# A change to a kernel

A Trainium2 kernel in raw Bass. Each change is traced through the code before it is run; then its result is given, and at the end why.

## The inputs

From the reference program:

~~~python
D_MODEL = 1024
BATCH = 1
SEQ = 512
DEPTH = 2
GRID_W = 64
CTX_LEN = 256
HEAD_DIM = 64
N_HEADS_A = 8
N_KV_A = 2
N_HEADS_B = 8
N_HEADS_C = 8
N_KV_C = 2
MIX_WIDTH = HEAD_DIM * (N_HEADS_A + N_HEADS_B + N_HEADS_C)
Q_BLOCK = 128
NB_ROWS = 8
NB_COLS = 16
WINDOW = 128
ROPE_THETA = 10000.0
EPS = 1e-6
IN_SIZES = (
    N_HEADS_A * HEAD_DIM, N_KV_A * HEAD_DIM, N_KV_A * HEAD_DIM,
    N_HEADS_B * HEAD_DIM, N_HEADS_B * HEAD_DIM, N_HEADS_B * HEAD_DIM,
    N_HEADS_C * HEAD_DIM, N_KV_C * HEAD_DIM, N_KV_C * HEAD_DIM,
    MIX_WIDTH,
)
IN_WIDTH = sum(IN_SIZES)
N_EVEN = (DEPTH + 1) // 2
N_ODD = DEPTH // 2
RNN_WIDTH = D_MODEL // 2
LRU_HEADS = 8
LRU_HEAD_DIM = RNN_WIDTH // LRU_HEADS
LRU_CONV = 4
LRU_C = 8.0
LRU_A_MIN = 0.9
LRU_A_MAX = 0.999
HYENA_WIDTH = D_MODEL // 2
HYENA_ORDER = 2
HYENA_SHORT_CONV = 3
FILTER_EMB = 33
FILTER_HIDDEN = 64
HYENA_DECAY_TARGET = 1e-2
HYENA_FAST_PCT = 0.3
HYENA_SLOW_PCT = 1.5
HYENA_SHIFT = 0.05
CONF_KERNEL = 31
N_MOD = 6
def setup_inputs(seed=0):
    out = dict(first_inputs(seed))
    for name, value in second_inputs(seed + 1).items():
        if name != "x":
            out[name + "_2"] = value
    return out
def setup_inputs(seed=0):
    import zlib
    import numpy as np
    out = dict(_drawn_inputs(seed))
    spreads = {}
    factors = {'q_norm_a': 8.0,
     'k_norm_a': 8.0,
     'rpb_b': 8.0,
     'sink_c': 8.0,
     'conv_a_b_2': 3.457,
     'lru_br_2': 64.0,
     'lru_bi_2': 38.52,
     'conv_b_b_2': 7.634,
     'cf_b1_2': 8.0,
     'cf_dw_b_2': 8.0,
     'cf_ln_g_2': 2.8,
     'cf_ln_b_2': 33.04,
     'cf_b2_2': 24.26,
     'norm2_g_2': 2.72}
    for name, (base, spread) in spreads.items():
        noise = np.random.default_rng([zlib.crc32(name.encode()), seed]).standard_normal(out[name].shape)
        drawn = base * np.exp(spread * noise) if base else spread * noise
        out[name] = __import__('jax').numpy.asarray(drawn.astype(out[name].dtype))
    for name, factor in factors.items():
        out[name] = (out[name] * factor).astype(out[name].dtype)
    return out
~~~

## The kernel

This version passes the check below. Parts that the changes do not touch are left out, as marked.

~~~python
import numpy as np
import concourse.bass as bass
from concourse import mybir
from contextlib import ExitStack
P = 128
D = 1024
KT = D // P
N = 512
NC = 256
NA = N + NC
TT = N // P
DEPTH = 2
HD = 64
GRID_W = 64
ROWS = N // GRID_W
N_EXPERTS = 16
CAP = 2 * N // N_EXPERTS
EPS = 1e-6
RING = 6
# ... lines 20 to 25 stand in the diff
VECTORS = [("norm_w", 16), ("final_norm_w", 8), ("norm1_g", 16), ("norm2_g", 16), ("final_g", 8),
           ("qn", 2), ("kn", 2), ("sink", 16), ("mod_b", 288), ("cvec", 32), ("conv_a_w", 16),
           ("conv_a_b", 4), ("lru_br", 8), ("lru_bi", 8), ("lru_lam", 8), ("conv_b_w", 36),
           ("conv_b_b", 12), ("filt_b1", 1), ("filt_b2", 1), ("filt_f0", 1), ("filt_f1", 1),
           ("filt_bias", 8), ("cf_b1", 16), ("cf_dw_w", (2 * TAPS + 1) * 8), ("cf_dw_b", 8),
           ("cf_ln_g", 8), ("cf_ln_b", 8), ("cf_b2", 8), ("iota", CAP), ("kscale", 4)]
NV = sum(n for _, n in VECTORS)
# ... lines 33 to 39 left out
NK = sum(n for _, n in CONSTS)
# ... lines 41 to 92 left out
def unit_order():
    first = [("ada", 0, u) for u in range(12)]
    mods = {1: [("ada", 1, u) for u in range(12)], 2: [("w_mod", 0, u) for u in range(24)],
            3: [("w_mod", 1, u) for u in range(24)]}
    for layer in range(DEPTH):
        u = 0
        for item in schedule(layer)[1]:
            if item[0] in ("k", "q"):
                first.append(("w_in", layer, u))
                u += 1
# ... lines 103 to 109 stand in the diff
    return first, second
class Count:
    def __init__(self):
        self.big = self.pt = 0
        self.seen = {}
# ... lines 115 to 117 left out
    def next(self, name, k=1):
        self.seen[name] = self.seen.get(name, 0) + k
        return self.value(self.seen[name], self.per.get(name, 0))
    def next_big(self):
        self.big += 1
        return self.big - 1
# ... lines 124 to 126 left out
    def fills(self, k):
        return self.value(k + 1, self.per.get("big", 0))
    def over(self, k):
        return self.value(k // 2 + 1, self.per.get("big", 0) // 2)
# ... lines 131 to 148 left out
def build(nc, A):
    F = mybir.dt.float32
# ... lines 151 to 157 left out
    with ExitStack() as ctx:
# ... lines 159 to 164 left out
        HT = sb("HT", [P, KT, NA])
# ... lines 166 to 171 left out
        RS = sb("RS", [P, NA])
# ... lines 173 to 175 left out
        BIG = [pb(f"BIG{s}", [P, 1024]) for s in range(2)]
# ... lines 177 to 182 left out
        def vec(name, a, n=1):
            return VEC[:, VOFF[name] + a:VOFF[name] + a + n]
# ... lines 185 to 203 left out
        at = Arena()
        U = at(12, NA)
        Q = at(2, NA)
        K = at(2, NA)
# ... lines 208 to 210 left out
        SG = at(2, NA)
        PROB = at(2, NA + 1)
        PTS = at(2, NA)
        RB = at(2, HD)
        BIAS = at(BIAS_SLOTS, 16 * HD)
# ... lines 216 to 240 stand in the diff
        FSMALL = RS[:, 0:640]
        HARG, HRND = const("cos"), const("sin")
        HID = sine_net
        hyena_slots = [(len(first_units) - 4 - len(HYENA_UNITS) + x) % RING for x in range(len(HYENA_UNITS))]
        FILT_W3 = W[:, hyena_slots[0], :]
# ... lines 246 to 248 left out
        HTF = HT[:, :, :].rearrange("p a b -> p (a b)")
        FS, FD, UT = (HTF[:, x * 2048:(x + 1) * 2048].rearrange("p (a b) -> p a b", b=N) for x in range(3))
        at = Arena()
# ... lines 252 to 255 left out
        at = Arena()
# ... lines 257 to 271 left out
        def sem(name):
            return ctx.enter_context(nc.semaphore(name))
# ... lines 274 to 277 left out
        unit_used = sem("unit_used")
        big_filled = sem("big_filled")
        big_free = [sem("big_free0"), sem("big_free1")]
# ... lines 281 to 300 left out
        act_chain = sem("act_chain")
        dve_chain = sem("dve_chain")
        pads_ready = sem("pads_ready")
        xa_ready = sem("xa_ready")
        hy_ready = sem("hy_ready")
        lam_exp = sem("lam_exp")
        decay_ready = sem("decay_ready")
        lru_gates = sem("lru_gates")
# ... lines 309 to 315 stand in the diff
        sin_ready = sem("sin_ready")
        filt_ready = sem("filt_ready")
        spec_ready = sem("spec_ready")
        glu_sig = sem("glu_sig")
        dw_base = sem("dw_base")
# ... lines 321 to 349 left out
        def _(sp):
            sp.dma_start(CONST[:, :], A["consts"]).then_inc(consts_loaded, 16)
            sp.dma_start(VEC[:, :], A["vecs"]).then_inc(consts_loaded, 16)
            def load(n, src):
                if n >= RING:
                    sp.wait_ge(unit_used, n - RING + 1)
                sp.dma_start(W[:, n % RING, :], src).then_inc(unit_loaded[n % RING], 16)
            def stream(base, source, count, start):
                done = start
                rounds = (count - done) // RING
                with sp.Fori(0, rounds) as i:
                    for s in range(RING):
                        n = base + done + s
                        sp.wait_ge(unit_used, i * RING + (n - RING + 1))
# ... lines 364 to 368 left out
            def experts(layer, base):
                srcs = [A[w][layer].rearrange("e (q k p) n -> (e q) p k n", k=2, p=P)
                        for w in ("exp_w1", "exp_w3", "exp_w2")]
                with sp.Fori(0, MOE_PAIRS) as i:
                    for s in range(MOE_UNITS):
                        which, q, expert = s // 8, s % 8 // 2, s % 2
                        n = base + s
                        sp.wait_ge(unit_used, i * MOE_UNITS + (n - RING + 1))
# ... lines 377 to 388 left out
            for k in range(KT):
                sp.wait_ge(out_ready, k + 1)
                sp.dma_start(A["out"][:, k, :], HT[:, k, 0:N]).then_inc(out_stored, 16)
            sp.wait_ge(out_stored, 16 * KT)
        @block.gpsimd
        def _(pool):
# ... lines 395 to 404 left out
            pool.dma_start(FSMALL, A["filt_small"]).then_inc(hyena_loaded, 16)
# ... lines 406 to 409 left out
        def _(pe):
            me = Count()
            unit = {"n": 0, "open": 0}
            def mm(out, lhsT, rhs, start, stop):
                ins = pe.matmul(out, lhsT, rhs, start=start, stop=stop)
                if unit["open"]:
                    assert not (start and stop)
                    ins.then_inc(unit_used, unit["open"])
                    unit["open"] = 0
                return ins
            def next_unit():
                n = unit["n"]
                unit["n"] += 1
                per = 16 * MOE_UNITS // RING
                pe.wait_ge(unit_loaded[n % RING], me.value(16 * (n // RING + 1), per))
                return W[:, n % RING, :]
            def unit_done():
                unit["open"] += 1
# ... lines 428 to 479 left out
            def attention(layer):
# ... lines 481 to 487 left out
                for what, x in order:
# ... lines 489 to 515 left out
                    elif what == "g":
                        project(w, slice(P, 2 * P), HT, nq)
                        unit_done()
# ... lines 519 to 594 left out
                        pe.wait_ge(sums_inverted, me.next("sums_inverted"))
                        pe.matmul(OP[:, P:2 * P], RB.rearrange("p h d -> p (h d)"), const("ident"),
                                  start=True, stop=True).then_inc(o_filled, 1)
                pe.wait_ge(y_ready, y_before[layer] + len(steps) // 2)
                for m in range(KT):
# ... lines 600 to 641 stand in the diff
                pe.wait_ge(sin_ready, me.next("sin_ready"))
                for o in range(2):
                    for t in range(TT):
                        k_use = me.next_big()
                        if k_use >= 2:
                            pe.wait_ge(big_free[k_use % 2], me.over(k_use - 2))
                        for way in range(2):
                            c = (o * 2 + way) * 512
                            ins = pe.matmul(BIG[k_use % 2][:, way * N:way * N + N], HID[0:65, t * P:t * P + P],
                                            FILT_W3[0:65, c:c + 512], start=True, stop=True)
                            if way == 0 and unit["open"]:
                                ins.then_inc(unit_used, unit["open"])
                                unit["open"] = 0
# ... lines 655 to 671 left out
                    if o == 0:
                        pe.wait_ge(hy_ready, 12)
                    else:
                        pe.wait_ge(big_free[conv_use % 2], me.over(conv_use))
                    for half in range(2):
# ... lines 677 to 679 left out
                        for t in range(2):
                            for c in range(4):
                                tok = (2 * half + t) * P
                                last = pe.transpose(BIG[k_use % 2][:, t * N + c * P:t * N + c * P + P],
                                                    HY[:, c, tok:tok + P], const("ident"))
# ... lines 685 to 714 left out
                for _ in HYENA_UNITS:
                    unit_done()
                pe.wait_ge(big_free[conv_use % 2], me.over(conv_use))
                pe.wait_ge(big_free[(conv_use - 1) % 2], me.over(conv_use - 1))
                for u in range(4):
                    w = next_unit().rearrange("p (k n) -> p k n", k=KT)
                    for half in range(2):
# ... lines 722 to 757 left out
            def experts(layer):
# ... lines 759 to 808 left out
                with pe.Fori(0, MOE_PAIRS) as i:
# ... lines 810 to 829 left out
                    for t in range(TT):
                        ins = pe.transpose(PT[:, t * P:t * P + P],
                                           GONEH[:, t, :, :].rearrange("p a b -> p (a b)"), const("ident"))
                        if t == 0:
                            ins.then_inc(unit_used, unit["open"])
# ... lines 835 to 852 left out
                    for m2 in range(4):
# ... lines 854 to 856 left out
                        for half in range(2):
# ... lines 858 to 860 left out
                            if m == 0:
                                last.then_inc(unit_used, unit["open"])
# ... lines 863 to 886 left out
        def _(act):
            me = Count()
            def norm(n, updates, shift):
                for k in range(KT):
                    if updates:
                        act.wait_ge(big_free[updates[k] % 2], me.over(updates[k]))
                    act.activation(HT[:, k, 0:n], XC[:, k, 0:n], ACT.Square).then_inc(squares, 1)
                k_use = me.next_big()
                act.wait_ge(big_filled, me.fills(k_use))
# ... lines 896 to 898 left out
                act.activation(RS[:, 0:n], RS[:, 0:n], ACT.Exp, scale=-0.5).then_inc(rs_ready, 1)
                if shift is None:
                    return
                for k in range(KT):
                    act.wait_ge(h_scaled, me.next("h_scaled"))
                    ins = act.activation(HT[:, k, 0:N], HT[:, k, 0:N], ACT.Identity, bias=shift(k, 0))
                    if n > N:
                        ins = act.activation(HT[:, k, N:n], HT[:, k, N:n], ACT.Identity, bias=shift(k, 1))
                    ins.then_inc(h_ready, 1)
            def attention(layer):
# ... lines 909 to 912 left out
                for what, x in order:
                    if what == "mod_rows":
                        mod_rows()
                    elif what in ("k", "q"):
# ... lines 917 to 921 left out
                        act.wait_ge(big_filled, me.fills(k_use))
                        dst = K[:, kv % 2, 0:n] if what == "k" else Q[:, x % 2, 0:n]
                        scale = HD ** -0.5 if what == "q" and kind != "A" else 1.0
                        act.activation(dst, BIG[k_use % 2][:, 0:n], ACT.Copy, scale=scale)\
                            .then_inc(big_free[k_use % 2], 1)
                        raw = (k_use, dst, n)
# ... lines 928 to 932 left out
                    elif what == "g":
                        k_use = me.next_big()
                        act.wait_ge(big_filled, me.fills(k_use))
                        act.activation(GATE_T[:, 0:nq], BIG[k_use % 2][:, 0:nq], ACT.Tanh, scale=0.5)\
                            .then_inc(gate_tanh, 1)
                    elif what.startswith("norm_"):
                        n = NA if what == "norm_k" else nq
                        k_use = me.next_big()
                        act.wait_ge(big_filled, me.fills(k_use))
                        scale, bias = (1.0 / HD, 0) if what == "norm_k" else (1.0, 1)
                        act.activation(SQT[:, 0:n], BIG[k_use % 2][:, 0:n], ACT.Ln, bias=EPSC[:, bias:bias + 1],
                                       scale=scale).then_inc(big_free[k_use % 2], 1)
                        act.wait_ge(big_free[k_use % 2], me.over(k_use))
                        act.activation(SQT[:, 0:n], SQT[:, 0:n], ACT.Exp, scale=-0.5).then_inc(qk_rs, 1)
# ... lines 947 to 957 left out
                    elif what == "E":
# ... lines 959 to 962 left out
                        act.activation(PROB[:, x % 2, 0:b - a], BIG[k_use % 2][:, a:b], ACT.Exp,
                                       bias=STAT[:, x % 4:x % 4 + 1],
                                       accum_out=STAT[:, 4 + x % 4:5 + x % 4]).then_inc(big_free[k_use % 2], 1)
                    elif what == "T":
# ... lines 967 to 970 left out
                        act.activation(PTS[:, x % 2, 0:w], PT[:, 0:w], ACT.Copy).then_inc(pt_free, 1)
# ... lines 972 to 976 left out
            def mod_rows():
                k_use = me.next_big()
                act.wait_ge(big_filled, me.fills(k_use))
# ... lines 980 to 982 left out
                act.activation(RS[:, :], BIG[k_use % 2][:, 0:NA], ACT.Copy).then_inc(big_free[k_use % 2], 1)
            mod_waits = [False]
            def square(raw):
                k_use, dst, n = raw
                act.wait_ge(big_free[k_use % 2], me.over(k_use))
# ... lines 988 to 993 stand in the diff
                    act.activation(XAR[:, t, 1:1 + N], BIG[k_use % 2][:, 0:N], ACT.Copy)
                    act.activation(CXR[:, t, 1:1 + NC], BIG[k_use % 2][:, N:NA], ACT.Copy)\
                        .then_inc(big_free[k_use % 2], 1)
                for t in range(4):
                    k_use = me.next_big()
# ... lines 999 to 1043 stand in the diff
                        k_use = me.next_big()
                        act.wait_ge(big_filled, me.fills(k_use))
                        for part in range(2):
                            ins = act.activation(KF[:, part * 4 + f, :], BIG[k_use % 2][:, part * N:part * N + N],
                                                 ACT.Copy, scale=vec("kscale", f))
                        ins.then_inc(big_free[k_use % 2], 1)
                    for half in range(2):
                        k_use = me.next_big()
                        act.wait_ge(big_filled, me.fills(k_use))
                        act.activation(UT[:, 2 * half:2 * half + 2, :],
                                       BIG[k_use % 2][:, :].rearrange("p (a b) -> p a b", b=N), ACT.Copy)\
# ... lines 1055 to 1059 left out
            def conformer():
                for j in range(KT):
                    k_use = me.next_big()
                    act.wait_ge(big_filled, me.fills(k_use))
                    act.activation(CSIG[:, j % 2, :], BIG[k_use % 2][:, N:1024], ACT.Sigmoid,
                                   bias=vec("cf_b1", KT + j)).then_inc(glu_sig, 1)
                    act.wait_ge(big_free[k_use % 2], me.over(k_use))
                    act.activation(CY[:, j, :], CU[:, j, :], ACT.Identity, bias=vec("cf_dw_b", j),
                                   scale=vec("cf_dw_w", TAPS * KT + j)).then_inc(dw_base, 1)
                mean_use = me.big
                me.big += 1
                for k in range(KT):
# ... lines 1072 to 1075 left out
                    act.activation(HT[:, k, 0:N], CY[:, k, :], ACT.Square).then_inc(squares, 1)
                k_use = me.next_big()
                act.wait_ge(big_filled, me.fills(k_use))
                act.activation(RS[:, 0:N], BIG[k_use % 2][:, 0:N], ACT.Ln, bias=EPSC[:, 0:1], scale=1.0 / D)\
                    .then_inc(big_free[k_use % 2], 1)
                act.wait_ge(big_free[k_use % 2], me.over(k_use))
                act.activation(RS[:, 0:N], RS[:, 0:N], ACT.Exp, scale=-0.5).then_inc(rs_ready, 1)
                for k in range(KT):
                    act.wait_ge(ln_scaled, me.next("ln_scaled"))
                    act.activation(CU[:, k, :], CY[:, k, :], ACT.Silu, bias=vec("cf_ln_b", k)).then_inc(h_ready, 1)
                uses = list(range(me.big, me.big + KT))
                for k in range(KT):
# ... lines 1088 to 1090 left out
                    act.wait_ge(big_filled, me.fills(k_use))
                    act.activation(CFT[:, k % 2, :], BIG[k_use % 2][:, 0:N], ACT.Identity,
                                   bias=vec("cf_b2", k)).then_inc(cf_add, 1)
                return uses
            def experts(layer):
                act.wait_ge(pt_free, me.pt_over(me.pt))
                act.activation(PROBS, PROBS, ACT.Exp).then_inc(logits_exp, 1)
                for t in range(TT):
                    k_use = me.next_big()
                    act.wait_ge(big_filled, me.fills(k_use))
                    act.activation(HTOK[:, t, :], BIG[k_use % 2][:, :], ACT.Copy).then_inc(big_free[k_use % 2], 1)
                me.pt += 3
                def gathered():
                    k_use = me.next_big()
                    act.wait_ge(big_filled, me.fills(k_use))
                    act.activation(XS.rearrange("p a b -> p (a b)"), BIG[k_use % 2][:, :], ACT.Copy)\
                        .then_inc(big_free[k_use % 2], 1)
                gathered()
                with act.Fori(0, MOE_PAIRS) as i:
# ... lines 1110 to 1112 left out
                    act.wait_ge(big_filled, me.fills(k_use))
# ... lines 1114 to 1118 left out
                    act.activation(HXT.rearrange("p a b -> p (a b)"), PT[:, :], ACT.Copy).then_inc(pt_free, 1)
                    k_use = me.next_big()
                    act.wait_ge(big_filled, me.fills(k_use))
                    act.activation(YK, BIG[k_use % 2][:, :], ACT.Copy).then_inc(big_free[k_use % 2], 1)
# ... lines 1123 to 1126 left out
            act.activation(CCS[:, 0:32], vec("cvec", 0, 32), ACT.Silu).then_inc(cvec_ready, 1)
# ... lines 1128 to 1150 left out
        def _(dve):
            me = Count()
            def link(ins):
                ins.then_inc(dve_chain, 1)
                dve.wait_ge(dve_chain, me.next("dve_chain"))
# ... lines 1156 to 1175 left out
            def add_gated(n, gates):
                for m in range(KT):
                    k_use = me.next_big()
                    dve.wait_ge(big_filled, me.fills(k_use))
# ... lines 1180 to 1184 left out
            def attention(layer):
# ... lines 1186 to 1189 left out
                for what, x in order:
# ... lines 1191 to 1197 left out
                    elif what == "v":
                        k_use = me.next_big()
                        dve.wait_ge(big_filled, me.fills(k_use))
                        dve.tensor_copy(V[:, kv % 2, :, :].rearrange("p a b -> p (a b)"),
                                        BIG[k_use % 2][:, 0:NA]).then_inc(big_free[k_use % 2], 1)
                    elif what == "g":
                        k_use = me.next_big()
                        dve.wait_ge(big_filled, me.fills(k_use))
                        dve.wait_ge(gate_tanh, me.next("gate_tanh"))
                        dve.scalar_tensor_tensor(SG[:, x % 2, 0:nq], GATE_T[:, 0:nq], 1.0,
                                                 BIG[k_use % 2][:, 0:nq], ALU.add, ALU.mult)\
                            .then_inc(big_free[k_use % 2], 1)
                    elif what.startswith("norm_"):
                        me.big += 1
                        dve.wait_ge(qk_rs, me.next("qk_rs"))
                        dst, n, w = (K[:, kv % 2, :], NA, "kn") if what == "norm_k" else (Q[:, x % 2, :], nq, "qn")
                        dve.scalar_tensor_tensor(dst[:, 0:n], dst[:, 0:n], vec(w, layer), SQT[:, 0:n],
                                                 ALU.mult, ALU.mult).then_inc(qk_normed, 1)
                        dve.wait_ge(qk_normed, me.next("qk_normed"))
                    elif what.startswith("rope_"):
                        dst = K[:, kv % 2, 0:N] if what == "rope_k" else Q[:, x % 2, 0:N]
                        k_use = me.next_big()
                        dve.wait_ge(big_filled, me.fills(k_use))
                        dve.tensor_tensor(ROPE_T, BIG[k_use % 2][:, 0:N], const("sin"), ALU.mult)\
                            .then_inc(big_free[k_use % 2], 1)
                        link(dve.tensor_tensor(dst, dst, const("cos"), ALU.mult))
                        dve.wait_ge(big_free[k_use % 2], me.over(k_use))
                        dve.tensor_tensor(dst, dst, ROPE_T, ALU.add).then_inc(qk_roped, 1)
                    elif what == "S":
# ... lines 1227 to 1229 left out
                        dve.wait_ge(big_filled, me.fills(k_use))
                        out = BIG[k_use % 2]
                        if kind == "B" and t < TT:
# ... lines 1233 to 1236 left out
                            ins = dve.tensor_tensor(out[:, 0:N], out[:, 0:N], BIAS[:, head % BIAS_SLOTS, a:a + N], ALU.add)
# ... lines 1238 to 1242 left out
                        if kind == "C":
                            a, b = score_span(kind, t)
                            if t < TT:
                                if t > 0:
                                    link(dve.tensor_tensor(out[:, a:a + P], out[:, a:a + P], const("mprev"), ALU.add))
                                if t < TT - 1:
                                    link(dve.tensor_tensor(out[:, N - P:N], out[:, N - P:N], const("mnext"), ALU.add))
                            head = j + 4 * h
                            link(dve.tensor_copy(out[:, NA:NA + 1], vec("sink", 8 * layer + head)))
# ... lines 1252 to 1272 left out
            def convolve(dst, raw, n, taps, weight, bias):
                link(dve.tensor_scalar(dst, raw[:, 0:n], weight(0), bias, ALU.mult, ALU.add))
                for j in range(1, taps):
                    ins = dve.scalar_tensor_tensor(dst, raw[:, j:j + n], weight(j), dst, ALU.mult, ALU.add)
                    if j < taps - 1:
                        link(ins)
                return ins
            def even_layer():
                for t in range(4):
                    k_use = me.next_big()
                    dve.wait_ge(big_filled, me.fills(k_use))
                    dve.wait_ge(big_free[(me.big - 1) % 2], me.over(me.big - 1))
                    link(convolve(XAC[:, t, :], XAR[:, t, :], N, 4, lambda j: vec("conv_a_w", j * 4 + t),
                                  vec("conv_a_b", t)))
# ... lines 1287 to 1318 stand in the diff
                link(dve.reciprocal(s, q))
                link(dve.tensor_tensor(s, s, e, ALU.mult))
                link(dve.tensor_tensor(s2, s, s, ALU.mult))
                link(dve.tensor_scalar(q, s2, 1.0 / 15, None, ALU.mult))
                for odd in (13, 11, 9, 7, 5, 3):
                    link(dve.scalar_tensor_tensor(q, q, 1.0 / odd, s2, ALU.add, ALU.mult))
                link(dve.scalar_tensor_tensor(q, q, 1.0, s, ALU.add, ALU.mult))
                link(dve.tensor_scalar(s2, vec("lru_lam", 0, 8), -1.0, 0.0, ALU.mult, ALU.max))
# ... lines 1327 to 1356 stand in the diff
                                                         ALU.mult, ALU.add)
                        else:
                            link(dve.tensor_tensor_scan(h[:, NA - 1:N - 1:-1], a[:, NA - 1:N - 1:-1],
# ... lines 1360 to 1370 stand in the diff
                        k_use = me.next_big()
                        dve.wait_ge(big_filled, me.fills(k_use))
                        out = BIG[k_use % 2]
                        fwd, bwd = FS[:, t, :], KF[:, t, :]
                        link(dve.tensor_tensor(fwd, out[:, 0:N], WIN[:, t, :], ALU.mult))
# ... lines 1376 to 1381 left out
                        dve.tensor_tensor(fwd, fwd, bwd, ALU.add).then_inc(filt_ready, 1)
# ... lines 1383 to 1387 left out
                    for f in range(4):
                        k_use = me.next_big()
                        dve.wait_ge(big_filled, me.fills(k_use))
# ... lines 1391 to 1404 left out
                        dve.tensor_tensor(zs, zs, t1, ALU.add).then_inc(spec_ready, 1)
                        dve.wait_ge(spec_ready, me.next("spec_ready"))
                    for c in range(4):
                        k_use = me.next_big()
                        dve.wait_ge(big_filled, me.fills(k_use))
                        u = HY[:, c, :]
                        link(dve.scalar_tensor_tensor(u, u, vec("filt_bias", o * 4 + c), BIG[k_use % 2][:, 0:N],
                                                      ALU.mult, ALU.add))
                        dve.tensor_tensor(u, u, HY[:, 4 * (o + 1) + c, :], ALU.mult)\
                            .then_inc(big_free[k_use % 2], 1)
                add_gated(N, lambda m, c: mod(2, 2, m, c))
            def conformer():
                for j in range(KT):
                    k_use = me.next_big()
                    dve.wait_ge(big_filled, me.fills(k_use))
                    dve.wait_ge(glu_sig, me.next("glu_sig"))
                    dve.scalar_tensor_tensor(CU[:, j, :], BIG[k_use % 2][:, 0:N], vec("cf_b1", j),
                                             CSIG[:, j % 2, :], ALU.add, ALU.mult).then_inc(big_free[k_use % 2], 1)
                    dve.wait_ge(dw_base, me.next("dw_base"))
                    shifts = [s for s in range(-TAPS, TAPS + 1) if s]
                    for s in shifts:
                        lo, hi = max(0, -s) * GRID_W, (ROWS - max(0, s)) * GRID_W
                        ins = dve.scalar_tensor_tensor(CY[:, j, lo:hi], CU[:, j, lo + s * GRID_W:hi + s * GRID_W],
                                                       vec("cf_dw_w", (s + TAPS) * KT + j), CY[:, j, lo:hi],
                                                       ALU.mult, ALU.add)
# ... lines 1430 to 1435 left out
                dve.wait_ge(big_filled, me.fills(k_use))
                for k in range(KT):
                    ins = dve.scalar_tensor_tensor(CY[:, k, :], BIG[k_use % 2][:, 0:N], -1.0 / D, CY[:, k, :],
                                                   ALU.mult, ALU.add)
# ... lines 1440 to 1443 left out
                for k in range(KT):
                    dve.scalar_tensor_tensor(CY[:, k, :], CY[:, k, :], vec("cf_ln_g", k), RS[:, 0:N],
                                             ALU.mult, ALU.mult).then_inc(ln_scaled, 1)
                for m in range(KT):
# ... lines 1448 to 1450 left out
                    dve.scalar_tensor_tensor(XC[:, m, 0:N], CFT[:, m % 2, :], mod(3, 2, m, 0), XC[:, m, 0:N],
                                             ALU.mult, ALU.add).then_inc(big_free[k_use % 2], 1)
            def experts(layer):
# ... lines 1454 to 1479 left out
                dve.tensor_scalar(slot, slot, -1.0, None, ALU.add).then_inc(slots_ready, 1)
# ... lines 1481 to 1494 left out
                with dve.Fori(0, MOE_PAIRS) as i:
# ... lines 1496 to 1504 left out
                    dve.wait_ge(big_filled, me.fills(k_use))
# ... lines 1506 to 1510 left out
                    for m2 in range(4):
                        k_use = me.next_big()
                        dve.wait_ge(big_filled, me.fills(k_use))
# ... lines 1514 to 1529 left out
            norm(N, vec("final_norm_w", 0, 8), None, None, XC, None).then_inc(block_done, 1)
# ... lines 1531 to 1536 left out
            dve.memset(HYR[:, :, N + 1:N + 4], 0.0).then_inc(pads_ready, 1)
# ... lines 1538 to 1550 left out
def constants():
# ... lines 1552 to 1555 left out
    half = HD // 2
# ... lines 1557 to 1595 left out
def lay_out(x):
# ... lines 1597 to 1603 left out
    vec = {
# ... lines 1605 to 1621 left out
        vec[name] = np.zeros((P, 1), f32)
# ... lines 1623 to 1630 left out
    def unit(w):
# ... lines 1632 to 1698 left out
    first, second = unit_order()
# ... lines 1700 to 1734 left out
~~~

## The check

Each version is built for the chip and then run in the instruction-level simulator with its race detector on. The run must end, and the outputs must be finite and agree with the reference within bounds. A version can fail by a data race, a semaphore race, a deadlock, NaN or inf, wrong values, a read of memory that it has not written, or a refusal by the build. The simulator fills memory that was never written with NaN and refuses most reads of bytes that still belong to an earlier tile. The race detector takes semaphore waits and drains, with what follows from them, as order. Queue order serves between TensorE's matmuls and transposes, except in the row-tile case below; on another engine it does not order a compute instruction's write after an earlier compute instruction's read, whatever the distance. It also counts as data races, when nothing orders them, two engines on one PSUM bank and 32-partition quadrant, reads included; two matmuls from different row tiles of one tiling mode into one bank and quadrant; and two Pool instructions in which different Q7 cores both read or both write the same 16 partitions, the cores being counted from each operand's start partition. A wait on an engine's compute instruction covers its earlier compute instructions. Most reads of SBUF or PSUM bytes last written under another tensor's name are refused, padding included.

## Change 1, to the kernel above

~~~diff
--- before.py
+++ after.py
@@ -20,6 +20,7 @@
 UNIT = 2048
 MASKED = -1e30
 PAIRS = [("B", j) for j in range(4)] + [("A", j) for j in range(4)] + [("C", j) for j in range(4)]
+LRU_BEFORE = [0, 3, 5, 8]
 HYENA_UNITS = ["filt_w3", "window", "dft_cos", "dft_sin", "dft_edge"]
 TAPS = ROWS - 1
 NF = N
@@ -103,7 +104,7 @@
             elif item[0] == "mod_rows":
                 first += [mods[item[1]].pop(0) for _ in range(MOD_UNITS)]
         first += [("w_out", layer, m) for m in range(KT)]
-    first += [("w_in_2", 0, u) for u in range(10)] + [("lru", 0, 0)]
+    first += [("w_in_2", 0, u) for u in range(4)] + [("lru", 0, 0)] + [("w_in_2", 0, u) for u in range(4, 10)]
     first += [(table, 0, 0) for table in HYENA_UNITS]
     first += [("w_out_2", 0, u) for u in range(4)]
     second = [("cf_w1", 0, u) for u in range(8)] + [("cf_w2", 0, u) for u in range(4)]
@@ -216,25 +217,21 @@
         ROPE_T = at(N)
         at = Arena()
         HY = at(12, N)
-        YA = at(4, N)
+        XAC = at(4, N)
+        YA = XAC
         lru_start = at.at
         GATE = at(4, N)
-        XAC = at(4, N)
         CXC = at(4, NC)
-        IX = at(8, NA)
-        raw_start = at.at
-        XAR = at(4, N + 4)
-        CXR = at(4, NC + 4)
-        HYR = at(2, N + 4)
-        raw_end = at.at
-        at.at = raw_start
+        LR = at(2, NA)
+        IX = at(2, NA)
         LA = at(2, NA)
         LT = at(NA)
         LH = at(2, NA)
         SPT = at(8, 8)
-        at.at = max(at.at, raw_end)
+        XAR = at(4, N + 4)
+        CXR = at(4, NC + 4)
+        HYR = at(2, N + 4)
         sine_net = at(N)
-        LR = HT[:, :, :]
         at.at = lru_start
         KF = at(8, N)
         ZF = at(8, N)
@@ -309,7 +306,6 @@
         lru_a = sem("lru_a")
         lru_v = sem("lru_v")
         lru_sqrt = sem("lru_sqrt")
-        lru_scanned = sem("lru_scanned")
         lru_done = sem("lru_done")
         hyena_loaded = sem("hyena_loaded")
         sin_arg = sem("sin_arg")
@@ -600,42 +596,45 @@
                     w = next_unit()[:, 0:12 * P].rearrange("p (k n) -> p k n", k=12)
                     project(w, slice(0, P), U, nq, 12)
                     unit_done()
+            def lru_gates_of(t, w):
+                pe.wait_ge(xa_ready, me.next("xa_ready"))
+                for d in range(2):
+                    for g in range(2):
+                        k_use = me.next_big()
+                        pe.wait_ge(big_free[k_use % 2], me.over(k_use - 2))
+                        lhsT = w[:, (g * 2 + d) * 4 + t, :]
+                        out = BIG[k_use % 2]
+                        pe.matmul(out[:, 0:N], lhsT, XAC[:, t, :], start=True, stop=True)
+                        pe.matmul(out[:, N:NA], lhsT, CXC[:, t, :], start=True, stop=True)\
+                            .then_inc(big_filled, 1)
             def even_layer():
+                lru_weights = None
                 for u in range(10):
+                    if u == 4:
+                        lru_weights = next_unit().rearrange("p (g n) -> p g n", n=P)
                     w = next_unit().rearrange("p (k n) -> p k n", k=KT)
                     for half in range(2):
+                        y = 2 * (u - 4) + half
+                        if y in (0, 6):
+                            if y == 0:
+                                pe.wait_ge(hyena_loaded, me.next("hyena_loaded", 16))
+                                lhsT, rhs = FSMALL[0:33, 0:64], FSMALL[0:33, 128:640]
+                            else:
+                                pe.wait_ge(sin_ready, me.next("sin_ready"))
+                                lhsT, rhs = FSMALL[0:64, 64:128], HID[0:64, :]
+                            k_use = me.next_big()
+                            pe.wait_ge(big_free[k_use % 2], me.over(k_use - 2))
+                            pe.matmul(BIG[k_use % 2][0:64, 0:N], lhsT, rhs, start=True, stop=True)\
+                                .then_inc(big_filled, 1)
+                        if y in LRU_BEFORE:
+                            lru_gates_of(LRU_BEFORE.index(y), lru_weights)
+                            if y == LRU_BEFORE[-1]:
+                                for _ in range(u - 3):
+                                    unit_done()
                         project(w, slice(half * P, half * P + P), HT, NA if u < 2 else N,
                                 follow=u == 0 and half == 0)
-                    unit_done()
-                    if u == 3:
-                        pe.wait_ge(hyena_loaded, me.next("hyena_loaded", 16))
-                        k_use = me.next_big()
-                        pe.wait_ge(big_free[k_use % 2], me.over(k_use - 2))
-                        pe.matmul(BIG[k_use % 2][0:64, 0:N], FSMALL[0:33, 0:64], FSMALL[0:33, 128:640],
-                                  start=True, stop=True).then_inc(big_filled, 1)
-                    if u == 6:
-                        pe.wait_ge(sin_ready, me.next("sin_ready"))
-                        k_use = me.next_big()
-                        pe.wait_ge(big_free[k_use % 2], me.over(k_use - 2))
-                        pe.matmul(BIG[k_use % 2][0:64, 0:N], FSMALL[0:64, 64:128], HID[0:64, :],
-                                  start=True, stop=True).then_inc(big_filled, 1)
-                w = next_unit().rearrange("p (g n) -> p g n", n=P)
-                pe.wait_ge(xa_ready, me.next("xa_ready", 4))
-                for t in range(4):
-                    for d in range(2):
-                        for g in range(2):
-                            k_use = me.next_big()
-                            if k_use >= 2:
-                                pe.wait_ge(big_free[k_use % 2], me.over(k_use - 2))
-                            lhsT = w[:, (g * 2 + d) * 4 + t, :]
-                            out = BIG[k_use % 2]
-                            ins = pe.matmul(out[:, 0:N], lhsT, XAC[:, t, :], start=True, stop=True)
-                            if unit["open"]:
-                                ins.then_inc(unit_used, unit["open"])
-                                unit["open"] = 0
-                            pe.matmul(out[:, N:NA], lhsT, CXC[:, t, :], start=True, stop=True)\
-                                .then_inc(big_filled, 1)
-                unit_done()
+                    if u < 4 or y > LRU_BEFORE[-1]:
+                        unit_done()
                 assert unit["n"] % RING == hyena_slots[0]
                 for _ in HYENA_UNITS:
                     next_unit()
@@ -988,6 +987,9 @@
                 act.activation(SQT[:, 0:n], dst, ACT.Square).then_inc(qk_squared, 1)
             def even_layer():
                 act.wait_ge(pads_ready, me.next("pads_ready"))
+                act.activation(SPT[:, 0, :], vec("lru_lam", 0, 8), ACT.Abs).then_inc(act_chain, 1)
+                act.wait_ge(act_chain, me.next("act_chain"))
+                act.activation(SPT[:, 1, :], SPT[:, 0, :], ACT.Exp, scale=-1.0).then_inc(lam_exp, 1)
                 for t in range(4):
                     k_use = me.next_big()
                     act.wait_ge(big_filled, me.fills(k_use))
@@ -999,45 +1001,44 @@
                     act.wait_ge(big_filled, me.fills(k_use))
                     act.activation(GATE[:, t, :], BIG[k_use % 2][:, 0:N], ACT.Gelu_apprx_tanh)\
                         .then_inc(big_free[k_use % 2], 1)
-                for t in range(12):
-                    if t == 0 or t == 6:
-                        me.big += 1
-                    if t == 4 or t == 10:
-                        act.wait_ge(sin_arg, me.next("sin_arg"))
-                        act.activation(HID[0:64, :], HARG[0:64, :], ACT.Sin).then_inc(sin_ready, 1)
-                    if t >= 2:
-                        act.wait_ge(hy_ready, t - 1)
-                    k_use = me.next_big()
-                    act.wait_ge(big_filled, me.fills(k_use))
-                    act.activation(HYR[:, t % 2, 1:1 + N], BIG[k_use % 2][:, 0:N], ACT.Copy)\
-                        .then_inc(big_free[k_use % 2], 1)
-                act.wait_ge(hy_ready, 12)
-                act.activation(SPT[:, 0, :], vec("lru_lam", 0, 8), ACT.Abs).then_inc(act_chain, 1)
-                act.wait_ge(act_chain, me.next("act_chain"))
-                act.activation(SPT[:, 1, :], SPT[:, 0, :], ACT.Exp, scale=-1.0).then_inc(lam_exp, 1)
-                first = me.big
-                for t in range(4):
+                def lru_gates_and_decay(t):
+                    if t > 0:
+                        act.wait_ge(lru_done, t)
+                    else:
+                        act.wait_ge(decay_ready, me.next("decay_ready"))
                     for d in range(2):
                         for g, (dst, name) in enumerate(((LR, "lru_br"), (IX, "lru_bi"))):
                             k_use = me.next_big()
                             act.wait_ge(big_filled, me.fills(k_use))
-                            act.activation(dst[:, d * 4 + t, :], BIG[k_use % 2][:, 0:NA], ACT.Sigmoid,
+                            act.activation(dst[:, d, :], BIG[k_use % 2][:, 0:NA], ACT.Sigmoid,
                                            bias=vec(name, d * 4 + t)).then_inc(big_free[k_use % 2], 1)
-                act.wait_ge(decay_ready, me.next("decay_ready"))
-                act.wait_ge(big_free[(me.big - 2) % 2], me.over(me.big - 2))
-                for t in range(4):
-                    for d in range(2):
-                        n = 2 * t + d
-                        s = d * 4 + t
-                        if n >= 2:
-                            act.wait_ge(lru_scanned, n - 1)
-                        act.activation(LA[:, n % 2, :], LR[:, s, :], ACT.Exp, scale=SPT[:, 7, s:s + 1])
-                        act.activation(LR[:, s, :], LR[:, s, :], ACT.Tanh, scale=SPT[:, 6, s:s + 1])\
-                            .then_inc(lru_a, 1)
                     for d in range(2):
                         s = d * 4 + t
+                        k_use = me.big - 4 + 2 * d
+                        act.wait_ge(big_free[k_use % 2], me.over(k_use))
+                        act.activation(LA[:, d, :], LR[:, d, :], ACT.Exp, scale=SPT[:, 7, s:s + 1])
+                        act.activation(LR[:, d, :], LR[:, d, :], ACT.Tanh, scale=SPT[:, 6, s:s + 1])\
+                            .then_inc(lru_a, 1)
+                def lru_roots():
+                    for d in range(2):
                         act.wait_ge(lru_v, me.next("lru_v"))
-                        act.activation(LR[:, s, :], LR[:, s, :], ACT.Sqrt).then_inc(lru_sqrt, 1)
+                        act.activation(LR[:, d, :], LR[:, d, :], ACT.Sqrt).then_inc(lru_sqrt, 1)
+                for t in range(12):
+                    if t == 0 or t == 6:
+                        me.big += 1
+                    if t in LRU_BEFORE:
+                        lru_gates_and_decay(LRU_BEFORE.index(t))
+                    if t >= 2:
+                        act.wait_ge(hy_ready, t - 1)
+                    k_use = me.next_big()
+                    act.wait_ge(big_filled, me.fills(k_use))
+                    act.activation(HYR[:, t % 2, 1:1 + N], BIG[k_use % 2][:, 0:N], ACT.Copy)\
+                        .then_inc(big_free[k_use % 2], 1)
+                    if t in LRU_BEFORE:
+                        lru_roots()
+                    if t == 1 or t == 7:
+                        act.wait_ge(sin_arg, me.next("sin_arg"))
+                        act.activation(HID[0:64, :], HARG[0:64, :], ACT.Sin).then_inc(sin_ready, 1)
                 for o in range(2):
                     me.big += TT
                     for f in range(4):
@@ -1287,32 +1288,6 @@
                     convolve(CXC[:, t, :], CXR[:, t, :], NC, 4, lambda j: vec("conv_a_w", j * 4 + t),
                              vec("conv_a_b", t)).then_inc(xa_ready, 1)
                 me.big += 4
-                link(dve.memset(HID[64:65, :], 1.0))
-                def sine_argument(x):
-                    magic = 1.5 * 2.0 ** 23
-                    two_pi = 2 * np.pi
-                    two_pi_hi = float(np.float32(6.28125))
-                    k_use = me.next_big()
-                    dve.wait_ge(big_filled, me.fills(k_use))
-                    arg, rnd = HARG[0:64, :], HRND[0:64, :]
-                    dve.tensor_scalar(arg, BIG[k_use % 2][0:64, 0:N], vec(f"filt_b{x + 1}", 0)[0:64],
-                                      vec(f"filt_f{x}", 0)[0:64], ALU.add, ALU.mult)\
-                        .then_inc(big_free[k_use % 2], 1)
-                    dve.wait_ge(big_free[k_use % 2], me.over(k_use))
-                    link(dve.tensor_scalar(rnd, arg, 1.0 / two_pi, magic, ALU.mult, ALU.add))
-                    link(dve.tensor_scalar(rnd, rnd, -magic, None, ALU.add))
-                    link(dve.scalar_tensor_tensor(arg, rnd, -two_pi_hi, arg, ALU.mult, ALU.add))
-                    link(dve.scalar_tensor_tensor(arg, rnd, -(two_pi - two_pi_hi), arg, ALU.mult, ALU.add))
-                    pi32 = 3.1415925
-                    dve.tensor_scalar(arg, arg, -pi32, pi32, ALU.max, ALU.min).then_inc(sin_arg, 1)
-                for t in range(12):
-                    if t % 6 == 0:
-                        sine_argument(t // 6)
-                    k_use = me.big
-                    me.big += 1
-                    dve.wait_ge(big_free[k_use % 2], me.over(k_use))
-                    convolve(HY[:, t, :], HYR[:, t % 2, :], N, 3, lambda j: vec("conv_b_w", j * 12 + t),
-                             vec("conv_b_b", t)).then_inc(hy_ready, 1)
                 dve.wait_ge(lam_exp, me.next("lam_exp"))
                 e, s, s2, q = (SPT[:, x, :] for x in (1, 2, 3, 4))
                 link(dve.tensor_scalar(q, e, 2.0, None, ALU.add))
@@ -1327,30 +1302,41 @@
                 link(dve.scalar_tensor_tensor(q, q, 2.0, s2, ALU.mult, ALU.add))
                 link(dve.tensor_scalar(SPT[:, 6, :], q, 8.0, None, ALU.mult))
                 dve.tensor_scalar(SPT[:, 7, :], q, -8.0, None, ALU.mult).then_inc(decay_ready, 1)
-                for t in range(4):
+                link(dve.memset(HID[64:65, :], 1.0))
+                def sine_argument(x):
+                    magic = 1.5 * 2.0 ** 23
+                    two_pi = 2 * np.pi
+                    two_pi_hi = float(np.float32(6.28125))
+                    k_use = me.next_big()
+                    dve.wait_ge(big_filled, me.fills(k_use))
+                    arg, rnd = HARG[0:64, :], HRND[0:64, :]
+                    dve.tensor_scalar(arg, BIG[k_use % 2][0:64, 0:N], vec(f"filt_b{x + 1}", 0)[0:64],
+                                      vec(f"filt_f{x}", 0)[0:64], ALU.add, ALU.mult)\
+                        .then_inc(big_free[k_use % 2], 1)
+                    dve.wait_ge(big_free[k_use % 2], me.over(k_use))
+                    link(dve.tensor_scalar(rnd, arg, 1.0 / two_pi, magic, ALU.mult, ALU.add))
+                    link(dve.tensor_scalar(rnd, rnd, -magic, None, ALU.add))
+                    link(dve.scalar_tensor_tensor(arg, rnd, -two_pi_hi, arg, ALU.mult, ALU.add))
+                    link(dve.scalar_tensor_tensor(arg, rnd, -(two_pi - two_pi_hi), arg, ALU.mult, ALU.add))
+                    pi32 = 3.1415925
+                    dve.tensor_scalar(arg, arg, -pi32, pi32, ALU.max, ALU.min).then_inc(sin_arg, 1)
+                def lru_inputs(t):
                     for d in range(2):
                         me.big += 2
-                        s = d * 4 + t
                         dve.wait_ge(big_free[(me.big - 1) % 2], me.over(me.big - 1))
-                        dve.tensor_tensor(IX[:, s, 0:N], IX[:, s, 0:N], XAC[:, t, :], ALU.mult)
-                        link(dve.tensor_tensor(IX[:, s, N:NA], IX[:, s, N:NA], CXC[:, t, :], ALU.mult))
-                for t in range(4):
+                        dve.tensor_tensor(IX[:, d, 0:N], IX[:, d, 0:N], XAC[:, t, :], ALU.mult)
+                        link(dve.tensor_tensor(IX[:, d, N:NA], IX[:, d, N:NA], CXC[:, t, :], ALU.mult))
                     for d in range(2):
-                        n = 2 * t + d
-                        s = d * 4 + t
-                        a = LA[:, n % 2, :]
                         dve.wait_ge(lru_a, me.next("lru_a"))
-                        link(dve.tensor_tensor(LT, a, a, ALU.mult))
-                        dve.scalar_tensor_tensor(LR[:, s, :], LT, 1.0, LR[:, s, :], ALU.add, ALU.mult)\
+                        link(dve.tensor_tensor(LT, LA[:, d, :], LA[:, d, :], ALU.mult))
+                        dve.scalar_tensor_tensor(LR[:, d, :], LT, 1.0, LR[:, d, :], ALU.add, ALU.mult)\
                             .then_inc(lru_v, 1)
                         dve.wait_ge(lru_v, me.next("lru_v"))
+                def lru_scans(t):
                     for d in range(2):
-                        n = 2 * t + d
-                        s = d * 4 + t
-                        a = LA[:, n % 2, :]
+                        a, h = LA[:, d, :], LH[:, d, :]
                         dve.wait_ge(lru_sqrt, me.next("lru_sqrt"))
-                        link(dve.tensor_tensor(LT, LR[:, s, :], IX[:, s, :], ALU.mult))
-                        h = LH[:, d, :]
+                        link(dve.tensor_tensor(LT, LR[:, d, :], IX[:, d, :], ALU.mult))
                         if d == 0:
                             link(dve.tensor_tensor_scan(h[:, N:NA], a[:, N:NA], LT[:, N:NA], 0.0, ALU.mult, ALU.add))
                             ins = dve.tensor_tensor_scan(h[:, 0:N], a[:, 0:N], LT[:, 0:N], h[:, NA - 1:NA],
@@ -1360,11 +1346,22 @@
                                                         LT[:, NA - 1:N - 1:-1], 0.0, ALU.mult, ALU.add))
                             ins = dve.tensor_tensor_scan(h[:, N - 1::-1], a[:, N - 1::-1], LT[:, N - 1::-1],
                                                          h[:, N:N + 1], ALU.mult, ALU.add)
-                        ins.then_inc(lru_scanned, 1)
-                        dve.wait_ge(lru_scanned, me.next("lru_scanned"))
+                        link(ins)
                     link(dve.tensor_tensor(LT[:, 0:N], LH[:, 0, 0:N], LH[:, 1, 0:N], ALU.add))
                     dve.tensor_tensor(YA[:, t, :], LT[:, 0:N], GATE[:, t, :], ALU.mult).then_inc(lru_done, 1)
                     dve.wait_ge(lru_done, me.next("lru_done"))
+                for t in range(12):
+                    if t % 6 == 0:
+                        sine_argument(t // 6)
+                    if t in LRU_BEFORE:
+                        lru_inputs(LRU_BEFORE.index(t))
+                    k_use = me.big
+                    me.big += 1
+                    dve.wait_ge(big_free[k_use % 2], me.over(k_use))
+                    convolve(HY[:, t, :], HYR[:, t % 2, :], N, 3, lambda j: vec("conv_b_w", j * 12 + t),
+                             vec("conv_b_b", t)).then_inc(hy_ready, 1)
+                    if t in LRU_BEFORE:
+                        lru_scans(LRU_BEFORE.index(t))
                 dve.wait_ge(unit_loaded[hyena_slots[1]], 16 * ((len(first_units) - 3 - len(HYENA_UNITS)) // RING + 1))
                 for o in range(2):
                     for t in range(TT):
~~~

### Trace

1. Hunks in order.
 - `LRU_BEFORE = [0, 3, 5, 8]`.
 - The `lru` unit moves ahead of `w_in_2` units 4 to 9.
 - Arena: YA aliases XAC. LR leaves HT for a [2, NA] buffer, and IX shrinks from 8 rows to 2. The raw buffers XAR, CXR, HYR no longer share bytes with LA, LT, LH, SPT.
 - `lru_scanned` goes.
 - PE: gates and sine matmuls are interleaved with the `w_in_2` projections, and unit releases are deferred.
 - ACT: the SPT start moves first; gates, decay and roots are interleaved.
 - DVE: the decay polynomial moves before the sines; inputs and scans are interleaved.

2. Do the three engines count BIG uses alike? Number them from 0 at the layer's start.
 - PE: 0-3 xa, 4-7 gate. At y=0: sine 8, gates 9-12, projection 13. y=1, 2: 14, 15. y=3: gates 16-19, projection 20. y=4: 21. y=5: gates 22-25, projection 26. y=6: sine 27, projection 28. y=7: 29. y=8: gates 30-33, projection 34. y=9 to 11: 35-37.
 - ACT: `me.big += 1` at t=0 skips 8, four gates take 9-12, the copy takes 13. t=3 takes 16-19 and 20. t=6 skips 27 and copies 28. It ends at 38.
 - DVE: `sine_argument(0)` takes 8, two `me.big += 2` pass 9-12, the convolution looks at 13, and t=6 takes 27.
 The total of 38 equals the former 8+14+16, so later bank parity is kept.

3. Weight ring. Let lru be unit L; u4 to u9 are L+1 to L+6, and the tables start at L+7. PE takes lru and then u4 at u=4, matching the new `first` order.
 - Six units, lru through u8, are held when u8 is wanted. Can u8 load? `load` needs `unit_used >= n - RING + 1` = L. Unit u3 (L-1) leaves `open` at 1, and the first `mm` of the y=0 projection adds it, giving L. u8 loads.
 - u9 needs L+1. At y=8 `for _ in range(u - 3)` calls `unit_done` five times, and the next projection's first `mm` adds 5, giving L+5.
 - u8 is closed after y=9 and added by u9's first `mm`: L+6. The last table, L+11, needs exactly L+6. u9's release goes on the first filter matmul through `if way == 0 and unit["open"]`.
 The new gate and sine matmuls use `pe.matmul` directly, so they never meet the start-and-stop assertion. The held weights are read only before the matmul that releases them.

4. Slot check: `assert unit["n"] % RING == hyena_slots[0]` sees the same count as before, since the unit was moved, not added. Packing of the host array sits in left-out lines; the printed `first, second = unit_order()` takes the order from the same function.

5. Arena overlaps, in elements after `lru_start` (8192). GATE 0-2048, CXC to 3072, LR to 4608, IX to 6144, LA to 7680, LT to 8448, LH to 9984, SPT to 10048, XAR to 12112, CXR to 13152, HYR to 14184, sine_net to 14696. KF and ZF take 0-8192, so sine_net survives them until the filter matmuls read it. The region formerly ended at 15912, so it shrinks. SPT can now be written early because it no longer lies under the raw buffers, which closes the loss of the `hy_ready` 12 wait in front of it.

6. SPT is written by ACT straight after `pads_ready`; could attention data still be in use there? The preceding norm has ACT send `squares` and wait for `big_filled`, and the `updates` waits of the norm before it stand behind DVE's use of the attention outputs. The pad memsets' exact place in DVE's program is partly left out; no fault can be drawn from it.

7. YA over XAC: DVE writes `YA[:, t, :]` at the end of `lru_scans(t)`. Readers of that row are PE's gates t and DVE's products. PE's gates are before ACT's sigmoids (`big_filled`), which are before DVE (`big_free`, `over(me.big - 1)`). The products are closed by `link` on the CXC half, which covers the XAC half before it. Rows of later t are other bytes. PE's wait `me.next("xa_ready")` gives 1, 2, 3, 4, one increment per channel after CXC's convolution.

8. Two-row LR, IX, LA reuse. At t=3 ACT waits `lru_done` 1, at 5 it waits 2, at 8 it waits 3. DVE raises it after all scans and products, each linked. So sigmoids cannot overwrite a live row. The removed `lru_scanned` waits guarded LA's alternation; `lru_done` plus `link(ins)` now do so.

9. ACT's decay: at t=0 `me.big` is 13, so `k_use = me.big - 4 + 2 * d` gives 9 and 11, which are the two LR gates. The waits are bank 1 counts from those uses, and PE cannot fill 11 before 9 is freed, so each count has one meaning. Exp then Tanh on LR: Tanh overwrites what Exp reads, with nothing between them. Is that a new hazard? The pair, its adjacency and its in-place form are textually those of the removed loop, so it is not introduced here, though its tolerance rests on the given fact that the old version passes. SPT rows 6 and 7 are covered by `decay_ready`.

10. DVE products: IX in place after `big_free` of uses 10 and 12; `lru_a` 1, 2; LT linked; LR under `lru_v` with DVE's own wait. ACT's roots take the same `lru_v` counts and raise `lru_sqrt`. The scan start `h[:, NA - 1:NA]` is read after a linked scan.

11. Deadlock walk, t=0. DVE finishes decay after `lam_exp`, then sine 8 frees bank 0, PE fills 10, ACT does 9-12, the decay, copy 13, then waits `lru_v`; DVE has reached `lru_inputs` without needing the root. DVE's convolution needs copy 13, already issued ahead of the roots. At t=3 ACT wants `lru_done` 1, which DVE gives after the t=0 roots. At y=6 PE wants `sin_ready` 1, given by ACT at t=1. At t=7 ACT wants `sin_arg` 2, after use 27. At t=8 `lru_done` 3 follows t=5. The loop goes forward.

12. HID and HARG: sine 1 rewrites HARG after use 27, whose PE matmul waited for the first Sin; the second Sin rewrites HID after `sin_arg` 2, behind that same matmul. HYR slots: ACT waits `hy_ready` t-1 as before. HT: FS and UT overwrite it only after fills that follow the last projection on PE, seen by DVE through the free of use 37.

13. The KF writes cover GATE, CXC and part of LR. ACT's last touch there is the t=8 roots, awaited through `lru_sqrt`; GATE's last read precedes the awaited `lru_done` 4.

14. Weighing: no certain or possible fault was found. The riskiest new access is YA written over XAC, closed by `dve.wait_ge(big_free[(me.big - 1) % 2], me.over(me.big - 1))`; the tightest count is the ring held at six, closed by u3's release on the y=0 projection. The forecast is a pass, with residual doubt in the left-out lines.

Verdict before the run: it passes the check (chance of passing: 88 in 100).

### Result

The version passed the check.

## Why change 1 passed

A near version deadlocked:

~~~text
DeadlockException: Deadlock detected!
simulate(): machine quiescent with 12 timeline(s) still parked — deadlock:
  Core 0: SP waits for PE, PE waits for SP.
  The program has branches, so an instruction said to be still to come may never run.
  Core 0: SP is stuck at I-14637 (FusedRegOps, just before kernel.py:360): unit_used (Sem109) is 128 and must be >= 129. PE I-7647 (Matmult, kernel.py:410) would add 6, but comes 1 instruction after I-7646, where PE is stuck; 42 more instructions would add to it.
[cut]
~~~

From that version to this one:

~~~diff
--- before.py
+++ after.py
@@ -629,12 +629,11 @@
                         if y in LRU_BEFORE:
                             lru_gates_of(LRU_BEFORE.index(y), lru_weights)
+                            if y == LRU_BEFORE[-1]:
+                                for _ in range(u - 3):
+                                    unit_done()
                         project(w, slice(half * P, half * P + P), HT, NA if u < 2 else N,
                                 follow=u == 0 and half == 0)
-                    if u != 4 + LRU_BEFORE[-1] // 2:
-                        if u < 4 or u > 4 + LRU_BEFORE[-1] // 2:
-                            unit_done()
-                    else:
-                        for _ in range(u - 2):
-                            unit_done()
+                    if u < 4 or y > LRU_BEFORE[-1]:
+                        unit_done()
                 assert unit["n"] % RING == hyena_slots[0]
                 for _ in HYENA_UNITS:
~~~

The place most likely to break is the weight ring. With the `lru` unit as L, its weights serve gates up to y=8. Units lru and u4 to u7 are therefore released late, and u8 brings the held units to `RING` = 6. By the code, SP may load u9 (L+6) only at `sp.wait_ge(unit_used, ...n - RING + 1)`, which is L+1, and PE needs that load in `next_unit` before u9's first matmul.

The version gets there because the loop `for _ in range(u - 3): unit_done()` runs at y=8, before that half's `project`. The first `mm` of u8's own projection then adds 5, so `unit_used` reaches L+5 before u9 is asked for.

The near version called `unit_done()` `u - 2` = 6 times only after u8's second half. `unit_done` merely raises `open`, and the next `mm` belongs to u9, which waits for its load. The message fits: `unit_used` is 128 and must be 129, so L = 128, and I-7647 would add 6 but comes one instruction after I-7646, where PE is stuck.

In this version u8's own release rides on u9's first `mm`, giving L+6, which the last table (L+11) needs exactly.

The trace in hindsight. The forecast was right. Step 3 decided it: L after y=0, L+5 during y=8, L+6 at u9; all recount correctly, and the message confirms L = 128.

Step 14 is true only for u8's load, and so incomplete, where it says the ring held at six is "closed by u3's release on the y=0 projection". That release lets u8 load; the near version had it too, stood at 128 and deadlocked. The five calls at y=8, which step 3 names, close it for u9.

Steps 4 and 6 rest partly on left-out lines (host packing, the pads' place). Step 9 rests on the old version passing for the Exp and Tanh pair on `LR`. The pass settles these for the simulator only; on the chip they are not run.

To carry over. When a change holds ring units longer, check that the instruction carrying the deferred release does not itself wait for a load that needs that release. Here the release must come before PE's wait for the unit that cannot yet load, for example on a matmul of the unit before it.
